# A change to a kernel

A Trainium2 kernel in Tile. Each change is traced through the code before it is run; then its result is given, and at the end why.

## The inputs

From the reference program:

~~~python
D_MODEL = 1024
BATCH = 1
SEQ = 256
DEPTH = 1
DEC_BATCH = 8
DEC_SEQ = 4
PAST_LEN = 2048
PAGE_SIZE = 128
D_CONV = D_MODEL // 2
CONV_WIDTH = 31
D_SSM = D_MODEL // 2
SSM_GROUP = 16
SSM_GROUPS = D_SSM // SSM_GROUP
SSM_STATE = 64
N_EXPERTS = 32
TOP_K = 4
D_FF = D_MODEL
SWIGLU_LIMIT = 7.0
SWIGLU_ALPHA = 1.702
DT_MIN = 1e-3
DT_MAX = 1e-1
LN_EPS = 1e-5
DN_ALPHA = (2 * DEPTH) ** 0.25
DN_BETA = (8 * DEPTH) ** -0.25
IN_COLS = 2 * D_CONV + D_SSM + 2 * D_MODEL
kernel_name = "gated_conv_s5_moe_decoder_step"
_first_inputs = setup_inputs
_narrow_inputs = setup_inputs
~~~

## The kernel

This version passes the check below. Parts that the changes do not touch are left out, as marked.

~~~python
import concourse.bass as bass
from concourse import mybir
F32 = mybir.dt.float32
I32 = mybir.dt.int32
U32 = mybir.dt.uint32
BF16 = mybir.dt.bfloat16
F32R = mybir.dt.float32r
AF = mybir.ActivationFunctionType
ALU = mybir.AluOpType
PSUM = bass.MemoryType.PSUM
P = 128
LEAD, KEEP = 2, 4
ON = {"B00": "V", "B01": "V", "B20": "V", "B21": "V", "B31": "V", "C10": "V", "C11": "V", "C20": "V", "C21": "V", "C30":
      "V", "C31": "V", "C40": "V", "C41": "V", "H2": "G", "L11": "V", "M0": "G", "M1": "G", "M2": "G", "R00": "V", "R01": "G",
      "R11": "G", "R21": "G", "R31": "G", "T00": "V", "T01": "A", "T02": "V", "T03": "A", "T10": "V", "T11": "A", "T20": "V",
      "T21": "A", "T30": "V", "T32": "V", "U01": "A", "U02": "V", "U03": "V", "U11": "A", "U12": "V", "U22": "V", "U23": "V",
      "U30": "G", "U32": "V", "W0": "V", "W2": "V", "W4": "V", "a0": "G", "a2": "G", "b01": "V", "b02": "V", "b03": "V", "b11":
      "V", "b20": "V", "b21": "V", "b22": "V", "b23": "V", "b30": "G", "b32": "G", "b33": "V", "g2": "G", "l2": "G", "l5": "G",
      "l6": "G", "m5": "V", "m7": "V", "n31": "G", "n33": "G", "n51": "G", "o0": "V", "o2": "V", "o3": "V", "o6": "V", "o7": "V",
      "p2": "G", "p6": "G", "pw4": "V", "q10": "G", "q11": "G", "q12": "G", "q15": "G", "q2": "G", "q5": "G", "q9": "G", "s1":
      "G", "sg2": "G", "sv0": "G", "x0": "V", "x1": "V", "x2": "V", "x3": "V", "y00": "A", "y10": "A", "y12": "A", "y21": "V",
      "y22": "A", "y31": "V", "z0": "V", "z1": "V", "z2": "V", "z3": "V", "z4": "V", "z6": "V"}
ORDER = """C3 w0 C2 C0 W0 C1 s0 s1 w1 W1 s2 w2 W2 s3 U0 g0 U1 U3 U2 w3 m t C4 a0 D3 W3 S0 r m D1 S1 S2 L0 D1 R0 L1 R1 m m g1 R2 a1 T m
R3 g2 D2 a2 g3 y0 a3 A1 y1 D1 F D1 A1 D8 x2 D2 m D3 x1 A1 m A2 D3 m D1 q8 e D1 A1 D1 A1 q11 A1 y2 D2 m A1 X1 D1 A1 D1 y3 D1
m q4 A1 q10 A1 D1 G0 X2 A1 q14 D1 A1 G1 A1 q9 G2 A1 q12 D1 A1 m D1 m x0 D2 A1 q15 A1 D3 A1 D2 q6 m D1 m D1 A1 D1 A1 D1 q7 D2
A1 D1 b0 q13 q2 A1 D1 A1 q0 A2 D1 G3 D1 m A1 D3 q1 D1 x3 q5 i D1 X3 A1 q3 m D1 m D1 o0 A1 D1 A1 m X0 o1 E M b1 n0 b2 o2 o3
b3 n1 n2 o4 I h0 n3 o5 n4 o6 o7 p0 p1 p2 h1 p3 p4 p5 p6 p7 p8 p9 k""".split()
MED = {"hh0": 0, "mg0": 0, "hh1": 1, "mg1": 1, "cb": 2, "mgh0": 2, "cs": 3, "mgh1": 3, "bb": 4, "H0": 4, "ge": 4, "sq": 4,
       "vh": 4, "xsq0": 4, "H1": 5, "yh": 5, "xa0": 5, "zs": 6, "rs": 6, "xa1": 6, "U": 7, "sv2": 7,
       "xsq1": 7, "b1m": 2, "v": 8, "hm0": 8, "scr": 7, "r4": 9, "yx": 9, "hm1": 9}
SBUF = 212 * 1024 - 4352
MAGIC = 12582912.0
TWO_PI = 6.283185
ALPHA = 2.0 ** 0.25
EPS = 1e-5
ENG = mybir.EngineType
# ... lines 37 to 42 stand in the diff
        self.nc, self.base, self.size, self.n = nc, nc.sbuf_top, size, 0
    def at(self, off, shape, dt, name):
        self.n += 1
        return self.nc.alloc_sbuf_tensor_at(f"{name}.{self.n}", list(shape), dt, offset=self.base + off)[:]
class Region:
    def __init__(self, mem, lo, hi):
        self.mem, self.lo, self.hi, self.tags = mem, lo, hi, {}
    def take(self, size):
        o = self.lo
        self.lo += -(-size // 32) * 32
        assert self.lo <= self.hi, (self.lo, self.hi)
        return o
    def reserve(self, tag, size, bufs=1):
        if tag not in self.tags:
            self.tags[tag] = [self.take(size) for _ in range(bufs)]
        return self.tags[tag]
    def tile(self, shape, dt, name, tag=None, bufs=1):
        size = 2 if dt == BF16 else 4
        for n in shape[1:]:
            size *= n
        o = self.reserve(tag or name, size, bufs)
        o.append(o.pop(0))
        return self.mem.at(o[-1], shape, dt, name)
class Slots:
    def __init__(self, mem, offs, words):
        self.mem, self.ready, self.words, self.held = mem, list(offs), words, {}
    def get(self, name, at=0):
        assert self.ready and name not in self.held, (name, list(self.held))
        self.held[name] = self.ready.pop(self.ready.index(at) if at else 0)
        return self.view(name, name)
    def view(self, name, new, lo=0, n=None):
# ... lines 74 to 82 stand in the diff
    def tr(name):
        return psum(name, 3, "tr")
    def small(shape, name, dt=F32, r=fp):
        return r.tile(shape, dt, name)
    o = fp.take(2240)
    early, late = (Region(fp.mem, o, o + 2240) for _ in range(2))
    def med(name, shape=(4, 288), low=None):
        n = 1
        for d in shape:
            n *= d
        t = (ms.view(name, low) if low else ms.get(name, mo[MED[name]]))[:, 0:n]
# ... lines 94 to 96 left out
    def part(name, new, i, n):
        return ms.view(name, f"{new}{i}", 288 * n * i, 288 * n).rearrange("p (a b) -> p a b", a=n)
    def h512(name):
        return fp.tile([P, 512], F32, tag="sg", bufs=2, name=name)
    def split(x, hi, lo, e=nc.vector):
        nc.scalar.copy(hi.bitcast(F32R), x)
        e.tensor_tensor(lo.bitcast(F32R), x, hi, op=ALU.subtract)
    def on(key, least="V"):
        return {"V": V, "G": g, "A": nc.scalar}[ON.get(key, least)]
    def cp(key, out, in_, least="A"):
        e = on(key, least)
        (e.copy if e is nc.scalar else e.tensor_copy)(out, in_)
    def wsplit(name, x, half, k, e):
        hi = fp.tile([P, 1024], F32, tag="hi", bufs=3, name=f"{name}h{half}")
        lo = wr.view(name, f"{name}l{half}", 1024 * half, 1024)
        split(x[:, 1024 * half:1024 * half + 1024], hi, lo, e)
        return [y.rearrange("p (k n) -> p k n", k=k) for y in (hi, lo)]
# ... lines 114 to 123 left out
    def tp(out, in_):
# ... lines 125 to 128 left out
    V = nc.vector
# ... lines 130 to 149 left out
    for nm, w in (("b_ada", 48), ("b_in", 28), ("b_dw", 4), ("conv_ln_g", 4), ("conv_ln_b", 4), ("b_pw", 8),
                  ("b_sv", 8), ("b_sg", 8), ("b_out", 8), ("ln1_g", 8), ("ln1_b", 8)):
# ... lines 152 to 191 left out
    V.tensor_scalar(kq, th, 0.15915494309189535, MAGIC, op0=ALU.mult, op1=ALU.add)
    V.tensor_scalar(kq, kq, MAGIC, None, op0=ALU.subtract)
# ... lines 194 to 196 left out
    V.tensor_scalar(ut, th, 0.15915494309189535, None, op0=ALU.mult)
    def frac(x, tmp):
        V.tensor_scalar(tmp, x, MAGIC, None, op0=ALU.add)
        V.tensor_scalar(tmp, tmp, MAGIC, None, op0=ALU.subtract)
# ... lines 201 to 232 left out
    tt(fr, fr, den.unsqueeze(1).to_broadcast([P, 2, 16]), op=ALU.mult)
# ... lines 234 to 255 left out
    G = ((slice(0, 64), slice(0, 16)), (slice(64, 128), slice(16, 32)))
# ... lines 257 to 269 left out
    tab = small([P, 2048], "tab")
# ... lines 271 to 276 left out
    nc.scalar.activation(tab, tab, AF.Sin, scale=TWO_PI)
# ... lines 278 to 282 left out
    W = [slot(f"W{i}").rearrange("p (a q) -> p a q", a=16) for i in range(2)]
# ... lines 284 to 306 left out
            on(f"C{k}{i}", "G").tensor_tensor(cld[i][:, :, k - 1], s4[:, i, o], s4[:, i, o + 1], op=ALU.subtract)
# ... lines 308 to 314 left out
        for nm in ORDER:
# ... lines 316 to 331 left out
    for nm in ORDER:
# ... lines 333 to 353 left out
        for _ in range(n):
# ... lines 355 to 394 left out
    def proj(nm, x=hx, ps=None, ks=None):
        ps = ps or psum(f"z{nm}")
        h, l, _ = ws[nm]
# ... lines 398 to 411 left out
    X = {}
    def st_s(j):
        ps = proj(f"s{j}")
# ... lines 415 to 438 left out
    def st_a(j):
        pa, sg = proj(f"a{j}"), X["sg"]
# ... lines 441 to 469 left out
        for _ in range(n):
            next(taps["D"], None)
    def st_A(n):
        for _ in range(n):
# ... lines 474 to 481 left out
        on(f"x{i}", "G").tensor_tensor(t, c, w, op=ALU.mult)
# ... lines 483 to 487 left out
    def gt(j):
# ... lines 489 to 493 left out
        ps = proj(f"q{j}")
        nc.scalar.activation(gt(j), ps, AF.Sigmoid, bias=vcol("b_in", 12 + j))
# ... lines 496 to 502 left out
    def st_S(n):
# ... lines 504 to 509 left out
        S = []
# ... lines 511 to 527 left out
    after = (slice(1, 64), slice(0, 63)), (slice(72, 73), slice(63, 64))
# ... lines 529 to 547 left out
                    on(f"R2{i}", "V" if i else "G").tensor_tensor(H[i][:, :, o], wv[:, 0, :, m], csn[:, i, :, m], op=ALU.mult)
# ... lines 549 to 583 left out
        ps, T, dg = psum("T"), X["T"], X["dg"]
# ... lines 585 to 604 left out
        ps = psum(f"y{r}")[:, 0:288].rearrange("p (j n) -> p j n", j=4)
# ... lines 606 to 636 left out
        h, l, _ = ws[f"{nm}{j - j % 2}"]
        c = slice(j % 2 * P, j % 2 * P + P)
        ps = psum(f"{nm}{j}")
# ... lines 640 to 649 left out
    lga = cst["lga"]
    def st_M(_):
        g1c, a2, b2 = md[1][:, 0:8], md[2][:, 0:8], md[1][:, 8:16]
        X.update(g1c=g1c, a2=a2, b2=b2)
# ... lines 654 to 664 left out
    def st_o(j):
# ... lines 666 to 671 left out
        pg = proj4("sg", j, X["ys"])
        sg = h512(f"sgs{j}")[:, 0:288]
        nc.scalar.activation(sg, pg, AF.Sigmoid, bias=vcol("b_sg", j))
        on(f"z{j}", "G").tensor_tensor(sg, sg, gt(8 + j), op=ALU.mult)
        pv = proj4("sv", j, X["ys"])
        V.scalar_tensor_tensor(mg(j), pv, vcol("b_sv", j), sg, op0=ALU.add, op1=ALU.mult)
        if j == 7:
            ms.free("yx", "yh")
    def st_E(_):
        st_D(100)
        st_A(100)
        fp.tags["hi"].insert(0, min(fp.tags["tap"]))
        ms.free("cb", "cs")
        X["on512"] = small([P, P], "on512", r=late2)
        g.memset(X["on512"], 1.0 / 512.0)
        g.tensor_tensor(v[0][:, :, 256:288].rearrange("p j (s i) -> p j s i", i=4), vs,
                        vcols("b_dw", 4).unsqueeze(2).unsqueeze(3).to_broadcast([P, 4, 8, 4]), op=ALU.add)
    def st_b(i):
        if i == 0:
            X["bs"] = slot("b1s")[0:32]
            nc.sync.dma_start(X["bs"], A["b1"][0])
        bs, bm = X["bs"], h512(f"bm{i}")[0:32, 0:256].bitcast(BF16)
        c = slice(512 * i, 512 * i + 512)
        for n, o in enumerate((b1h[0:32, c], bm)):
            cp(f"b{i}{n}", o, bs[:, c])
            if n:
                cp(f"b{i}2", b1h[32:64, c], bs[:, c])
            on(f"B{i}{n}", "G").tensor_tensor(bs[:, c], bs[:, c], o, op=ALU.subtract)
        cp(f"b{i}3", b1h[64:96, c], bs[:, c])
        if i == 3:
            wr.free("b1s")
    M = (P, P, 32)
    lgt = small([P, 3, 32], "lgt", r=late)
    lgb = small([P, 3, 32], "lgb", r=late)
    def st_i(_):
        wrt = X["wrt"] = small([P, 8, 32], "wrt", r=late2)
        q.dma_start(wrt, A["w_router"][0].rearrange("(k p) e -> p k e", p=P))
        X["brt"] = small([P, 32], "brt", r=late)
        q.dma_start(X["brt"], A["b_router"].to_broadcast([P, 32]))
        X["tri"] = small([P, P], "tri", r=late2)
# ... lines 712 to 717 stand in the diff
        X["bb"] = [b2[:, :, 0:1].to_broadcast([P, 8, P]), small([P, 8, 32], "b2s", r=late2)]
        g.tensor_copy(X["bb"][1].rearrange("p k (s i) -> p k s i", i=4), b2[:, :, 1:9].unsqueeze(3).to_broadcast([P, 8, 8, 4]))
        g.tensor_tensor(X["wrp"], X["wrt"], a2[:, :, 0:1].to_broadcast([P, 8, 32]), op=ALU.mult)
    def st_h(i):
        m = M[i + 1]
        for h in range(2):
            ps = psum(f"h2b{i}_{h}")
            for k in range(4):
                nc.tensor.matmul(ps[0:m, k * P:k * P + P], X["bb"][i][:, 4 * h + k], ident, start=True, stop=True)
            nc.scalar.copy(X["h2b"][0:m, i, 512 * h:512 * h + 512], ps[0:m])
        ps = psum(f"lgb{i}")
# ... lines 729 to 732 left out
    def st_n(i):
        if i == 0:
# ... lines 735 to 737 left out
            for c in (slice(0, 2), slice(2, 4)):
                tt(v[0][:, c], v[0][:, c], pmn[:, 0:288].unsqueeze(1).to_broadcast([P, 2, 288]), op=ALU.subtract)
            X["sq"] = med("sq")
            nc.scalar.activation(X["sq"], v[0], AF.Square)
        elif i == 1:
# ... lines 743 to 745 left out
            ms.free("sq")
            rs = X["rs"] = med("rs", (1, 288))[:, 0]
            nc.scalar.activation(rs, pvr[:, 0:288], AF.Sqrt, bias=cst["eps"])
        elif i == 2:
            V.reciprocal(X["rs"], X["rs"])
            X["sv2"] = med("sv2")
            for h in range(2):
                c = slice(2 * h, 2 * h + 2)
                on(f"n2{h}").tensor_tensor(v[0][:, c], v[0][:, c], X["rs"].unsqueeze(1).to_broadcast([P, 2, 288]), op=ALU.mult)
            ms.free("rs")
        elif i == 3:
# ... lines 757 to 771 left out
        ps = tr("g2")
# ... lines 773 to 776 left out
    def st_p(j):
        if j == 0:
            X["mgh"] = [med(f"mgh{i}") for i in range(2)]
            X["mgl"] = [part(f"mg{i // 4}", f"mgl{i // 4}", i % 4, 1)[:, 0] for i in range(8)]
            xa = X["xa"] = [med(f"xa{i}") for i in range(2)]
# ... lines 782 to 798 left out
    for nm in ORDER:
        do[nm[0]](int(nm[1:] or 0))
        pump()
    xa, wrt, wrp, brt, tri, h2b, g1c, a2, mgh, mgl = (X[n] for n in (
# ... lines 803 to 809 left out
    first = [psum(f"zo{j}") for j in range(3)]
# ... lines 811 to 814 left out
        ps = first[j][:, 0:288] if j < 3 else proj(f"o{j}", mp)
# ... lines 816 to 850 left out
    ps = psum("lgv")
# ... lines 852 to 855 left out
    nc.scalar.activation(rsc[:, 0:2], ps[:, 96:98], AF.Sqrt, bias=cst["eps"])
    nc.scalar.activation(rsc[0:32, 2:3], ps[0:32, 98:99], AF.Sqrt, bias=cst["eps"][0:32])
    V.reciprocal(rsc, rsc)
    for t in range(3):
        V.scalar_tensor_tensor(lgt[0:M[t], t], ps[0:M[t], 32 * t:32 * t + 32], rsc[0:M[t], t:t + 1], lgb[0:M[t], t], op0=ALU.mult, op1=ALU.add)
    for j in range(8):
        y, z = hm[j // 4][:, j % 4, 0:256], xa[j // 4][:, j % 4, 0:256]
# ... lines 863 to 866 left out
    def to_rows(t, h):
        ps, m = psum(f"th{t}_{h}"), M[t]
        for i in range(4):
            tp(ps[0:m, i * P:i * P + P], hm[h][:, i, t * P:t * P + m])
        c = slice(512 * h, 512 * h + 512)
        V.scalar_tensor_tensor(h2[0:m, t, c], ps[0:m], rsc[0:m, t:t + 1], h2b[0:m, t // 2, c], op0=ALU.mult, op1=ALU.add)
    tv8 = small([P, 3, 8], "tv8", r=late)
    ti8 = small([P, 3, 8], "ti8", U32, late)
# ... lines 875 to 879 left out
    oh = h512("oh")[:, 0:384].rearrange("p (t e k) -> p t e k", t=3, k=4)
    msk = small([P, 3, 32], "msk", r=late)
    tt(oh, iotaj[:, 0:32].unsqueeze(1).unsqueeze(3).to_broadcast([P, 3, 32, 4]),
       tf8[:, :, 0:4].unsqueeze(2).to_broadcast([P, 3, 32, 4]), op=ALU.is_equal)
    V.tensor_reduce(msk, oh, axis=mybir.AxisListType.X, op=ALU.add)
    for rr in (slice(32, 64), slice(64, 128)):
        V.memset(msk[rr, 2], 0.0)
    ps = tr("pos")[:, 0:96].rearrange("p (t e) -> p t e", t=3)
    to_rows(0, 0)
    to_rows(1, 0)
    to_rows(0, 1)
    nc.tensor.matmul(ps, tri, msk, start=True, stop=False)
    nc.tensor.matmul(ps[:, 1:3], ones[:, 0:1].to_broadcast([P, P]), msk[:, 0:1].to_broadcast([P, 2, 32]), start=False, stop=False)
    nc.tensor.matmul(ps[:, 2], ones[:, 0:1].to_broadcast([P, P]), msk[:, 1], start=False, stop=True)
    V.tensor_copy(cnt[32:33], ps[32:33, 2])
    V.scalar_tensor_tensor(posm, ps, 1.0, msk, op0=ALU.add, op1=ALU.mult)
# ... lines 896 to 901 stand in the diff
    nc.scalar.activation(rsc[32:64, 2:3], ones[32:64, 0:1], AF.Sigmoid)
    sm = small([P, 3, 1], "sm", r=late)
    V.tensor_reduce(sm, ex, axis=mybir.AxisListType.X, op=ALU.add)
    V.reciprocal(sm, sm)
    tt(ex, ex, sm.to_broadcast([P, 3, 4]), op=ALU.mult)
    tt(oh, oh, ex.unsqueeze(2).to_broadcast([P, 3, 32, 4]), op=ALU.mult)
    V.tensor_reduce(comb, oh, axis=mybir.AxisListType.X, op=ALU.add)
# ... lines 909 to 926 stand in the diff
    b1v = b1s3.rearrange("p (u c n) -> p u c n", u=2, c=4)
    todo = [(e, i) for e in range(NE) for i in range(12)]
    at = (NE - 1) * 12 + TAIL
    todo[at:at] = [(NE, i) for i in range(len(tail))]
    def load(n):
        for e, i in todo[:n]:
            t = wring.get(f"w_{e}_{i}").rearrange("p (h d) -> p h d", h=2)
            if e == NE:
                tail[i](t)
            elif i < 8:
                nc.sync.dma_start(t.rearrange("p h d -> p (h d)"), w1[e, i * P:(i + 1) * P, :])
            else:
                nc.sync.dma_start(t, w2[e, (i - 8) * 2 * P:(i - 7) * 2 * P, :].rearrange("(h p) d -> p h d", p=P))
            wt.setdefault(e, []).append(t)
        del todo[:n]
# ... lines 942 to 969 stand in the diff
        sg = at_(o_sg + 1024 * m, [P, 256], f"sg{nm}")
        nc.scalar.activation(sg, g1, AF.Sigmoid, scale=1.702)
# ... lines 972 to 978 stand in the diff
            if k in fill:
# ... lines 980 to 991 stand in the diff
        for m, (a, t) in enumerate(bs):
            for h in range(2):
                o = 256 * m + 128 * h
                nc.tensor.transpose(tp[:, o:o + P], a[:, h * P:h * P + P], ident)
        for m, (a, t) in enumerate(bs):
            nc.scalar.copy(t, tp[:, 256 * m:256 * m + 256])
    def ff2(e, b, ys, r, fill={}):
        y = bank("CBA"[b and 1 + b % 2], f"y_{e}_{b}")
        at = ats[b if b < 2 else 2 + b % 2]
        for kt in range(8):
            if kt in fill:
                fill[kt]()
            c, h = kt // 2, kt % 2
            for q in range(4):
                nc.tensor.matmul(y[32 * q:32 * q + 32, 0:256], at[:, h * P + 32 * c:h * P + 32 * c + 32],
                                 wt[e][8 + c][:, h, 256 * q:256 * q + 256], start=kt == 0, stop=kt == 7, tile_position=(0, 32 * q))
        for q in range(4):
            i, s = slice(32 * q, 32 * q + 32), slice(256 * q, 256 * q + 256)
# ... lines 1010 to 1048 stand in the diff
            u = at_(o_atx, [P, 256], f"us{nm}")
# ... lines 1050 to 1081 stand in the diff
        with tc.If(reg > 32 * b, label=f"{half}{e}_{b}"):
            if b < 5:
                hint(e, reg, half, b + 1)
            end = f(b)
            if b < 5:
                rest(e, reg, half, f, b + 1)
# ... lines 1088 to 1118 stand in the diff
            return end
        rest(e, reg, "b", f)
        return None if e + 1 == NE else tokens(e + 1)
    steps = pre()
    load(len(wring.ready))
    def step(n=1):
        for _ in range(n):
# ... lines 1126 to 1153 stand in the diff
                    nc.gpsimd.tensor_tensor(acc[:, t], acc[:, t], g[:, 0], op=ALU.mult)
                    nc.gpsimd.tensor_tensor(acc[:, t], acc[:, t], x[:, t], op=ALU.add)
                nc.gpsimd.tensor_tensor(accs, accs, g[:, 1, 256:512], op=ALU.mult)
                nc.gpsimd.tensor_tensor(accs, accs, g[:, 1, 0:256], op=ALU.add)
            if last:
                nc.gpsimd.tensor_tensor(wt[NE][0][0:64, 0], ysp[0:64], wt[NE][1][0:64, 0], op=ALU.mult)
# ... lines 1160 to 1169 stand in the diff
                final("", p1, gst, wt[NE][0][:, 0], ysp, wt[NE][1])
            if e == 0:
                step(3)
                nc.gpsimd.memset(ysp[64:128], 0.0)
def kernel_body(tc, A, O, ring):
    nc = tc.nc
    mem = Mem(nc, SBUF)
    cp = Region(mem, 0, 33 * 1024 + 512)
    with tc.tile_pool(name="dram", bufs=1, space=bass.MemoryType.DRAM) as dr:
        cc = cp.tile([P, 480], F32, name="consts")
        nc.scalar.dma_start(cc, A["params"][:, 0:480])
        ones = cp.tile([P, 4], F32, name="ones")
        nc.vector.memset(ones, 1.0)
        eps = cp.tile([P, 1], F32, name="eps")
        nc.vector.memset(eps, EPS)
        cst = {"ident": cc[:, 0:128], "iota": cc[:, 128:448], "pm32": cc[:, 448:480], "ones": ones, "eps": eps, "lga": cp.tile([P, 16], F32, name="lga")}
        o = cp.take(12288)
# ... lines 1187 to 1199 stand in the diff
        wr = Slots(mem, [cp.take(0) + 8192 * i for i in range(ring)], 2048)
        o = cp.lo + 8192 * ring
        fp, sb = Region(mem, o, SBUF), Region(mem, o, SBUF)
        mo = [fp.take(4672) for _ in range(4)]
        fp.reserve("hi", 4096, 3)
        fp.reserve("tap", 2048, 2)
        m6 = [fp.take(4672) for _ in range(6)]
        mo += [m6[i] for i in (0, 4, 5, 1, 2, 3)]
        fp.reserve("tab", 8192)
# ... lines 1209 to 1215 stand in the diff
                for n, size in sizes.items():
                    place[n] = sb.take(size)
                assert sb.lo <= end, (sb.lo, end)
                sb.lo = end
            wr.ready += [sb.take(8192) for _ in range((m6[4] - sb.lo) // 8192)]
            put(m6[4], acts=2048, accs=1024, G=1536)
# ... lines 1222 to 1228 stand in the diff
            nc.gpsimd.dma_start(b2s, A["b2"][0])
            ident = cst["ident"]
            def pre():
                ps = pm.tile([P, 512], F32, tag="m", bufs=2, name="cbt")
                for t in range(3):
                    nc.tensor.transpose(ps[0:32, t * P:t * P + P], comb[:, t, :], ident)
                cbt = mem.at(place["sg"], [96, 288], F32, "cbts")[64:96]
                nc.scalar.copy(cbt, ps[0:32, 0:288])
                for t in range(2):
                    for n in range(2):
                        ps = pm.tile([P, 512], F32, tag="sc", bufs=2, name=f"b2_{t}_{n}")
                        nc.tensor.matmul(ps, cbt[:, t * P:t * P + P], b2s[:, n * 512:n * 512 + 512], start=True, stop=True)
                        a = acc[:, t, n * 512:n * 512 + 512]
                        nc.vector.tensor_tensor(a, a, ps, op=ALU.add)
                ps = pm.tile([P, 512], F32, tag="sc", bufs=2, name="b2_s")
                for c in range(4):
                    nc.tensor.matmul(ps[32 * c:32 * c + 32, 0:256], cbt[:, 256:288], b2s[:, c * 256:c * 256 + 256],
                                     start=True, stop=True, tile_position=(64, 32 * c))
                nc.vector.tensor_tensor(accs, accs, ps[:, 0:256], op=ALU.add)
                yield
                ps = pm.tile([P, 512], F32, tag="sc", bufs=2, name="rsb")
                dg = mem.at(place["G"], [P, 3, P], F32, "dg")
                for t in range(3):
                    m = P if t < 2 else 32
                    nc.vector.tensor_scalar(dg[0:m, t, 0:m], ident[0:m, 0:m], rsc[0:m, t:t + 1], None, op0=ALU.mult)
                    nc.tensor.matmul(ps[:, t * P:t * P + m], ones[0:m, 0:1].to_broadcast([m, P]), dg[0:m, t, 0:m], start=True, stop=True)
                for j in range(8):
                    x = xa[j // 4][:, j % 4]
# ... lines 1257 to 1263 stand in the diff
                        for i in range(4):
                            nc.tensor.transpose(ps[:, i * P:i * P + P], xa[h][:, i, t * P:t * P + P], ident)
                        nc.scalar.copy(ys[:, 512 * h:512 * h + 512], ps)
                    nc.scalar.dma_start(x1d[t * P:t * P + P], ys)
                    if t:
                        break
                    ps = pm.tile([P, 512], F32, tag="m", bufs=2, name="txs")
                    xs = mem.at(place["G"], [P, 256], F32, "x1ss")
                    for j in range(8):
                        c, i = j // 2, j % 2
                        nc.tensor.matmul(ps[32 * c:32 * c + 32, i * P:i * P + P], xa[j // 4][:, j % 4, 256:288], ident,
                                         start=True, stop=True, tile_position=(0, 32 * c))
                    nc.scalar.copy(xs, ps[:, 0:256])
                    nc.scalar.dma_start(xsd, xs)
                    yield
                wr.free("xa")
            def tail_x(t):
                nc.sync.dma_start(t, x1d.rearrange("(t p) d -> p t d", t=2))
            def tail_g(t):
                nc.sync.dma_start(t[:, 0], modd[0:1, 0:1024].to_broadcast([P, 1024]))
                nc.sync.dma_start(t[:, 1, 0:256], xsd)
                for c in range(4):
                    n = slice(256 * c, 256 * c + 256)
                    nc.sync.dma_start(t[32 * c:32 * c + 32, 1, 256:512], modd[1:9, n].unsqueeze(1).to_broadcast([8, 4, 256]))
                    for i, w in enumerate(("ln2_g", "ln2_b")):
                        nc.sync.dma_start(t[32 * c:32 * c + 32, 1, 512 + 256 * i:768 + 256 * i], A[w][:, n].to_broadcast([32, 256]))
            lnt = mem.at(h2off, [P, 2, 1024], F32, "lnt")
            yp = O["y_prompt"].rearrange("b (t p) d -> p (b t) d", p=P)
            H = [slice(0, 512), slice(512, 1024)]
            def ln_rows():
                for i, n in enumerate(("ln2_g", "ln2_b")):
                    nc.sync.dma_start(lnt[:, i], A[n].to_broadcast([P, 1024]))
            def psum(name, tag):
                return pm.tile([P, 512], F32, tag=tag, bufs=1 + (len(tag) > 1), name=name)
            def first(nm):
                p1 = [psum(f"s1{h}{nm}", "AB"[h]) for h in range(2)]
                for h in range(2):
                    nc.tensor.matmul(p1[h], ident, acc[:, 1, H[h]], start=True, stop=False)
                return p1
            def final(nm, p1, gst, ysg, ys, g):
# ... lines 1304 to 1326 left out
                ss = psum(f"ss{nm}", "D")
                for c in range(4):
                    nc.tensor.matmul(ss[32 * c:32 * c + 32, 0:256], gst[:, 256:288], ys[:, c * 256:c * 256 + 256],
                                     start=True, stop=True, tile_position=(0, 32 * c))
                for h in range(2):
                    share(1, h, p1[h], False)
                V.tensor_scalar(m4, cst["pm32"].unsqueeze(1).to_broadcast([P, 4, 32]), 0.25, None, op0=ALU.mult)
                m4 = m4.rearrange("p c n -> p (c n)")
                for h in range(2):
                    V.tensor_tensor(acc[:, 0, H[h]], acc[:, 0, H[h]], p0[h], op=ALU.add)
                    V.bn_stats(sts[0][:, h], acc[:, 0, H[h]])
                V.bn_aggr(mvs[0][:, 0:2], sts[0])
                r0 = rstd(mvs[0], mvs[0][:, 1:2])
                V.tensor_tensor(u, ss[:, 0:256], g[:, 1, 256:512], op=ALU.mult)
                r0()
                for h in range(2):
                    norm_p(acc[:, 0, H[h]], acc[:, 0, H[h]], mvs[0], lnt[:, 0, H[h]], lnt[:, 1, H[h]], h == 0)
                V.tensor_tensor(accs, accs, u, op=ALU.add)
                V.bn_stats(sq[:, 0:6], accs)
                V.bn_aggr(sq[:, 8:10], sq[:, 0:6])
                mm = psum(f"fm{nm}", "sc")
# ... lines 1348 to 1355 left out
                V.scalar_tensor_tensor(sq[:, 11:12], sq[:, 10:11], sq[:, 10:11], sq[:, 9:10], op0=ALU.mult, op1=ALU.add)
                mm = psum(f"fv{nm}", "sc")
                nc.tensor.matmul(mm[:, 0:1], m4, sq[:, 11:12], start=True, stop=True)
                r1()
                r2 = rstd(mv, mm[:, 0:1])
                norm(acc[:, 1, H[0]], p1[0], mvs[1], lnt[:, 0, H[0]], lnt[:, 1, H[0]])
                r2()
                norm(acc[:, 1, H[1]], p1[1], mvs[1], lnt[:, 0, H[1]], lnt[:, 1, H[1]])
                norm(accs, accs, mv, g[:, 1, 512:768], g[:, 1, 768:1024])
# ... lines 1365 to 1371 stand in the diff
_OUT = [('y_prompt', (1, 256, 1024)), ('y_sample', (128, 256)), ('states', (128, 2, 16, 9)),
        ('conv_s', (128, 4, 8, 30)), ('conv_p', (128, 4, 30))]
_RING = 12
def _layout(I):
    import numpy as np
    f = np.float32
    def cols(v):
        return v.reshape(-1, 128).T
    def gp(v):
        return v.reshape(16, 128).T
    c = np.concatenate([I['c_prompt'], I['c_sample']])
# ... lines 1383 to 1385 left out
    parts = [np.eye(128), np.broadcast_to(np.arange(320), (128, 320)), np.tile(np.eye(32), (4, 1)),
             np.triu(np.ones((128, 128)), 1),
             c.T.reshape(8, 128, 9).transpose(1, 0, 2).reshape(128, 72),
             gp(I['lam_re'][0]), gp(I['lam_im'][0]), gp(np.repeat(I['log_dt'][0], 64)), np.tile(I['d_skip'][0].reshape(16, 32).T, (4, 1))]
# ... lines 1390 to 1392 left out
    x = np.concatenate([I['x_prompt'][0], I['x_sample'].reshape(32, 1024)])
    w = I['w_in'][0]
    sel = [np.arange(1024, 1280), np.arange(1280, 1536)]
    sel += [np.concatenate([np.arange(j * 128, j * 128 + 128), np.arange(512 + j * 128, 640 + j * 128)]) for j in range(4)]
    sel += [np.arange(1536 + 256 * j, 1792 + 256 * j) for j in range(8)]
    L = {n: I[n] for n in _RAW}
    L['params'] = np.concatenate([p.astype(f) for p in parts], 1)
    L['xT'] = x.T.reshape(8, 128, 288).transpose(1, 0, 2)
    L['scT'] = I['state_conv'][0].reshape(240, 4, 128).transpose(2, 1, 0)
    L['w_in'] = np.stack([w[:, s].reshape(8, 128, 2, 128).transpose(1, 2, 0, 3).reshape(128, 2048) for s in sel])
# ... lines 1403 to 1405 left out
    return {n: np.ascontiguousarray(a, dtype=f) for n, a in L.items()}
def _unlayout(R):
    import numpy as np
    st = R['states'].reshape(2, 64, 2, 16, 9).transpose(2, 4, 3, 0, 1).reshape(2, 9, 32, 64)
    cs = R['conv_s'].transpose(2, 3, 1, 0).reshape(1, 8, 30, 512)
    cp = R['conv_p'].transpose(2, 1, 0).reshape(1, 1, 30, 512)
    c = np.ascontiguousarray
    return (R['y_prompt'], c(R['y_sample'].reshape(4, 8, 4, 256).transpose(1, 2, 0, 3)).reshape(8, 4, 1024), c(cp), c(st[0:1, 0:1]), c(st[1:2, 0:1]), c(cs), c(st[0:1, 1:]), c(st[1:2, 1:]))
def kernel(**inputs):
# ... lines 1415 to 1419 left out
    arrays, A, O = {}, {}, {}
    for name, a in _layout({n: np.asarray(v) for n, v in inputs.items()}).items():
        arrays[f"in_{name}_dram"] = a
        A[name] = nc.dram_tensor(f"in_{name}_dram", a.shape, mybir.dt.from_np(a.dtype), kind="ExternalInput").ap()
    for name, shape in _OUT:
        O[name] = nc.dram_tensor(f"out_{name}_dram", shape, F32, kind="ExternalOutput").ap()
# ... lines 1426 to 1429 left out
~~~

## The check

Each version is built for the chip and then run in the instruction-level simulator with its race detector on. The run must end, and the outputs must be finite and agree with the reference within bounds. A version can fail by a data race, a semaphore race, a deadlock, NaN or inf, wrong values, a read of memory that it has not written, or a refusal by the build. The simulator fills memory that was never written with NaN and refuses most reads of bytes that still belong to an earlier tile. Tile gives a tile its slot at its first write; tiles of one tag take their slots in the order in which the code first writes them, while other ready work may be reordered; a deadlock over slots is found when the kernel is built.

## Change 1, to the kernel above

~~~diff
--- before.py
+++ after.py
@@ -37,6 +37,7 @@
 NE = 32
 NB = 9
 TAIL = 0
+NONE = 512
 class Mem:
     def __init__(self, nc, size):
         nc.alloc_sbuf_tensor("sbuf", (P, size // 4), F32, side="right")
@@ -74,9 +75,10 @@
         return self.mem.at(self.held[name] + 4 * lo, (P, n or self.words), F32, new)
     def free(self, *names):
         self.ready += [self.held.pop(n) for n in names]
-def front(tc, A, O, cst, wr, mo, ms, fp, pm, hp, hl, h2, comb, posm, cnt, modd, rsc, b1h):
+def front(tc, A, O, cst, wr, mo, ms, fp, pm, hp, hl, h2, h2d, cm, posm, cnt, modd, rsc, b1h):
     nc = tc.nc
     ident, iotaj, ones = cst["ident"], cst["iota"], cst["ones"]
+    comb = cm[:, :, :, 0]
     slot = wr.get
     def psum(name, bufs=4, tag="mm"):
         return pm.tile([P, 512], F32, tag=tag, bufs=bufs, name=name)
@@ -712,6 +714,11 @@
         q.dma_start(X["tri"], A["params"][:, 480:608])
     def st_I(_):
         g.memset(lgt, 0.0)
+        pid = h512("pid")[:, 0:P]
+        g.tensor_tensor(pid, ident, iotaj[:, 0:P], op=ALU.mult)
+        V.tensor_reduce(pid[:, 0:1], pid, axis=mybir.AxisListType.X, op=ALU.add)
+        for t in range(3):
+            g.tensor_scalar(cm[:, t, :, 1], pid[:, 0:1].to_broadcast([P, 32]), 1.0, float(P * t - NONE), op0=ALU.mult, op1=ALU.add)
         X["wrp"] = small([P, 8, 32], "wrp", r=late2)
         a2, b2 = X["a2"], X["b2"]
         X["h2b"] = fp.tile([P, 2, 1024], F32, "h2b", "tab")
@@ -896,6 +903,8 @@
     V.tensor_scalar(posm, posm, -1.0, None, op0=ALU.add)
     for t, h in ((1, 1), (2, 0), (2, 1)):
         to_rows(t, h)
+    for t in range(3):
+        g.dma_start(h2d[t * P:t * P + M[t]], h2[0:M[t], t])
     ex = small([P, 3, 4], "ex", r=late)
     tt(ex, tv8[:, :, 0:4], tv8[:, :, 0:1].to_broadcast([P, 3, 4]), op=ALU.subtract)
     nc.scalar.activation(ex, ex, AF.Exp)
@@ -909,18 +918,21 @@
     for rr in (slice(32, 64), slice(64, 128)):
         V.memset(comb[rr, 2], 0.0)
     return xa, lga
-def moe(tc, sb, wring, pm, ident, iotaj, h2, comb, posm, cnt, b1s3, sel, place, acc, accs, w1, w2, tail, pre, ln_rows, first, final):
+def moe(tc, sb, wring, pm, ident, iotaj, h2, h2d, h2off, cm, posm, cnt, b1s3, sel, place, acc, accs, w1, w2, tail, pre, ln_rows, first, final):
     nc = tc.nc
     engs = [ENG.PE, ENG.DVE, ENG.Activation]
+    with_pool = engs + [ENG.Pool]
     def at_(o, shape, name):
         return sb.mem.at(o, shape, F32, name)
     def bank(tag, name):
         return pm.tile([P, 512], F32, tag=tag, bufs=1, name=name)
-    o_ac, o_s, o_g1, o_sg, o_ht, o_yp, o_y1, o_g, o_gst, o_ac2, o_htx, o_atx = (
-        place[n] for n in ("acts", "S", "g1", "sg", "ht", "ysp", "y1", "G", "gst", "acts2", "htx", "atx"))
+    o_ac, o_g1, o_sg, o_ht, o_yp, o_y1, o_g, o_gst, o_ac2, o_atx, o_tab = (
+        place[n] for n in ("acts", "g1", "sg", "ht", "ysp", "y1", "G", "gst", "acts2", "atx", "tab"))
     acts = [at_(o + 1024 * j, [P, 256], f"acts{2 * i + j}") for i, o in enumerate((o_ac, o_ac2, o_ac2 + 2048)) for j in range(2)]
     ats = [at_(o + 1024 * j, [P, 256], f"at{2 * i + j}") for i, o in enumerate((o_sg, o_atx)) for j in range(2)]
-    hts = [at_(o, [P, 4, P], f"ht{i}") for i, o in enumerate((o_ht, o_htx))]
+    gs, gsx = (at_(h2off + 4096 * i, [P, 1024], f"gs{i}") for i in range(2))
+    ht, htx = at_(o_ht, [P, 8, P], "ht"), at_(h2off + 8192, [P, 8, P], "htx")
+    tabs = [(t[:, 0:2], t[:, 2:3].bitcast(U32)) for t in (at_(o_tab + 32 * i, [P, 3], f"tab{i}") for i in range(4))]
     ysp = at_(o_yp, [P, 1024], "ysp")
     ysx = at_(o_y1, [P, 1024], "ysx")
     wt = {}
@@ -942,28 +954,42 @@
     def done(e, ks):
         wring.free(*(f"w_{e}_{k}" for k in ks))
         load(len(ks))
-    def onehot(e, p):
-        s = at_(o_sg if p else o_s, [P, 3, 64], f"S_{e}_{p}")
-        nc.vector.tensor_tensor(s, iotaj[:, p * 64:p * 64 + 64].unsqueeze(1).to_broadcast([P, 3, 64]),
-                                posm[:, :, e:e + 1].to_broadcast([P, 3, 64]), op=ALU.is_equal)
+    def onehot(e, lo=None):
+        s = at_(o_g, [P, 3, P], f"S_{e}_{lo}")
+        if lo is None:
+            o, bc = s.rearrange("p t (n s) -> p t n s", n=2), [P, 3, 2, 64]
+            i, x = iotaj[:, 0:64].unsqueeze(1).unsqueeze(2), posm[:, :, e:e + 2].unsqueeze(3)
+        else:
+            o, bc = s, [P, 3, P]
+            i, x = iotaj[:, lo:lo + P].unsqueeze(1), posm[:, :, e:e + 1]
+        nc.vector.tensor_tensor(o, i.to_broadcast(bc), x.to_broadcast(bc), op=ALU.is_equal)
         return s
-    def gather_mm(e, p, s):
-        nm = f"_{e}_{p}"
-        g = pm.tile([P, 512], F32, tag="m", bufs=2, name=f"ga{nm}")
+    def lists(e, s, tab, pair):
+        nm, n = f"_{e}_{pair}", 4 if pair else 2
+        (tf, ti), ps = tab, pm.tile([P, 512], F32, tag="m", bufs=2, name=f"li_{e}_{pair}")
         for t in range(3):
-            for c in range(2):
-                nc.tensor.matmul(g[64 * c:64 * c + 64, :], s[:, t, :], h2[:, t, c * 512:c * 512 + 512],
-                                 start=t == 0, stop=t == 2, tile_position=(0, 64 * c))
-        gs = at_(o_g1, [P, 512], f"gs{nm}")
-        nc.scalar.copy(gs, g)
-        return gs
-    def gather_tr(e, p, gs):
-        ht = hts[p > 0]
-        tp = pm.tile([P, 4, P], F32, tag="m", bufs=2, name=f"gt_{e}_{p}")
-        for h in range(4):
-            nc.tensor.transpose(tp[:, h], gs[:, h * P:h * P + P], ident)
-        nc.scalar.copy(ht, tp)
-        return ht
+            nc.tensor.matmul(ps[:, 0:n], s[:, t], cm[:, t].rearrange("p e c -> p (e c)")[:, 2 * e:2 * e + n], start=t == 0, stop=t == 2)
+        nc.vector.tensor_scalar(tf[:, 0:1], ps[:, 1:2], float(NONE), None, op0=ALU.add)
+        nc.vector.tensor_copy(ti, tf[:, 0:1])
+        for i in range(2) if pair else ():
+            nc.vector.tensor_copy(tf[64 * i:64 * i + 64, 1:2], ps[64 * i:64 * i + 64, 2 * i:2 * i + 1])
+        if not pair:
+            nc.vector.tensor_copy(tf[:, 1:2], ps[:, 0:1])
+    def fetch(g, tab):
+        nc.gpsimd.indirect_dma_start(out=g, out_offset=None, in_=h2d, in_offset=bass.IndirectOffsetOnAxis(ap=tab[1], axis=0),
+                                     bounds_check=287, oob_is_err=False)
+    def columns(nm):
+        for h in range(2):
+            tp = pm.tile([P, 4, P], F32, tag="m", bufs=2, name=f"gt{nm}_{h}")
+            for i in range(4):
+                nc.tensor.transpose(tp[:, i], gs[:, P * (4 * h + i):P * (4 * h + i) + P], ident)
+            (nc.vector.tensor_copy if h else nc.scalar.copy)(ht[:, 4 * h:4 * h + 4], tp)
+    def columns_x(nm, m):
+        r = slice(64 * m, 64 * m + 64)
+        tp = pm.tile([P, 8, 64], F32, tag="m", bufs=2, name=f"gt{nm}")
+        for k in range(8):
+            nc.tensor.transpose(tp[:, k], gsx[r, P * k:P * k + P], ident[r, r])
+        nc.scalar.copy(htx[:, :, r], tp)
     def silu(nm, a, g, m=0):
         g1 = at_(o_g1 + 1024 * m, [P, 256], f"g1{nm}")
         nc.vector.tensor_scalar_min(g1, g[:, 0:256], 7.0)
@@ -972,7 +998,7 @@
         nc.vector.tensor_scalar(a, g[:, 256:512], -7.0, 7.0, op0=ALU.max, op1=ALU.min)
         nc.vector.scalar_tensor_tensor(a, a, 1.0, g1, op0=ALU.add, op1=ALU.mult)
         nc.vector.tensor_tensor(a, a, sg, op=ALU.mult)
-    def ff1_mm(e, ht, r, w, outs, fill={}):
+    def ff1_mm(e, h, w, outs, fill={}):
         for c, (o, tp) in enumerate(outs):
             nc.tensor.matmul(o, sel[0:96, e:e + 1].to_broadcast([96, w]), b1v[0:96, :, c, :], start=True, stop=False, tile_position=tp)
         for k in range(8):
@@ -980,12 +1006,12 @@
                 fill[k]()
             wk = wt[e][k].rearrange("p u (c n) -> p c u n", c=4)
             for c, (o, tp) in enumerate(outs):
-                nc.tensor.matmul(o, ht[:, k % 4, 64 * (k // 4) + r:64 * (k // 4) + r + w], wk[:, c], start=False, stop=k == 7,
-                                 tile_position=tp)
+                nc.tensor.matmul(o, h[:, k], wk[:, c], start=False, stop=k == 7, tile_position=tp)
     def ff1(e, b, fill={}):
         gu = bank("ABC"[b and 1 + b % 2], f"gu_{e}_{b}")
         outs = [(gu[32 * c:32 * c + 32, :].rearrange("p (u n) -> p u n", u=2), (0, 32 * c)) for c in range(4)]
-        ff1_mm(e, hts[b > 1], 32 * (b % 2), 32, outs, fill)
+        h = htx[:, :, 32 * b - 64:32 * b - 32] if b > 1 else ht[:, :, 64 * (e % 2) + 32 * b:64 * (e % 2) + 32 * b + 32]
+        ff1_mm(e, h, 32, outs, fill)
         silu(f"_{e}_{b}", acts[b], gu, b % 2)
     def act_tr(nm, bs, tag="D"):
         tp = bank(tag, f"at{nm}")
@@ -1010,39 +1036,24 @@
             if e + 1 == NE and b < 2:
                 nc.vector.tensor_tensor(wt[NE][0][r:r + 32, 0, s], y[i, 0:256], wt[NE][1][i, 0, s], op=ALU.mult)
             (nc.vector.tensor_copy if q % 2 and b else nc.scalar.copy)(ys[r:r + 32, s], y[i, 0:256])
-    def gates_a(o, e, p, n):
-        nm = f"_{e}_{p}_{n}"
-        ne, np = (n, 1) if p == 0 else (1, n)
-        g = at_(o, [P, 3, n, 64], f"G{nm}")
-        bc = [P, 3, n, 64]
-        io = iotaj[:, p * 64:p * 64 + 64 * np].rearrange("p (n s) -> p n s", n=np).unsqueeze(1).to_broadcast(bc)
-        def per(x):
-            return x[:, :, e:e + ne].unsqueeze(3).to_broadcast(bc)
-        nc.vector.tensor_tensor(g, io, per(posm), op=ALU.is_equal)
-        nc.vector.tensor_tensor(g, g, per(comb), op=ALU.mult)
+    def gates(o, nm, tab):
+        g = at_(o, [P, 288], f"gst{nm}")
+        nc.vector.tensor_scalar(g, iotaj[:, 0:288], tab[0][:, 0:1], tab[0][:, 1:2], op0=ALU.is_equal, op1=ALU.mult)
         return g
-    def gates_b(o, nm, g, n):
-        W = 64 * n
-        gp = pm.tile([P, 512], F32, tag="m", bufs=2, name=f"gp{nm}")
-        for t in range(3):
-            nc.tensor.transpose(gp[0:W, t * P:t * P + P], g[:, t].rearrange("p e s -> p (e s)"), ident)
-        gst = at_(o, [P, 288], f"gst{nm}")
-        nc.scalar.copy(gst[0:W], gp[0:W, 0:288])
-        return gst
-    def scatter(nm, gst, ys, W, gated=False):
+    def scatter(nm, gst, ys, gated=False):
         for t in range(2):
             for n in range(2):
                 sc = pm.tile([P, 512], F32, tag="sc", bufs=2, name=f"sc{nm}_{t}_{n}")
-                nc.tensor.matmul(sc, gst[0:W, t * P:t * P + P], ys[0:W, n * 512:n * 512 + 512], start=True, stop=True)
+                nc.tensor.matmul(sc, gst[:, t * P:t * P + P], ys[:, n * 512:n * 512 + 512], start=True, stop=True)
                 a = acc[:, t, n * 512:n * 512 + 512]
                 if gated:
-                    u = at_(o_htx, [P, 512], f"u{nm}_{t}_{n}")
+                    u = at_(o_g1, [P, 512], f"u{nm}_{t}_{n}")
                     nc.vector.tensor_tensor(u, sc, wt[NE][1][:, 0, n * 512:n * 512 + 512], op=ALU.mult)
                     sc = u
                 nc.vector.tensor_tensor(a, a, sc, op=ALU.add)
         ss = pm.tile([P, 512], F32, tag="sc", bufs=2, name=f"ss{nm}")
         for c in range(4):
-            nc.tensor.matmul(ss[32 * c:32 * c + 32, 0:256], gst[0:W, 256:288], ys[0:W, c * 256:c * 256 + 256],
+            nc.tensor.matmul(ss[32 * c:32 * c + 32, 0:256], gst[:, 256:288], ys[:, c * 256:c * 256 + 256],
                              start=True, stop=True, tile_position=(0, 32 * c))
         ss = ss[:, 0:256]
         if gated:
@@ -1050,32 +1061,34 @@
             nc.vector.tensor_tensor(u, ss, wt[NE][1][:, 1, 256:512], op=ALU.mult)
             ss = u
         nc.vector.tensor_tensor(accs, accs, ss, op=ALU.add)
-    def more(e, reg, p):
-        nm = f"_{e}_{p}"
-        ht = gather_tr(e, p, gather_mm(e, p, onehot(e, p)))
-        gu = [bank("BC"[m], f"gu{nm}_{m}") for m in range(2)]
-        ff1_mm(e, ht, 0, 64, [(gu[c // 2][64 * (c % 2):64 * (c % 2) + 64, :].rearrange("p (u n) -> p u n", u=2), (0, 64 * (c % 2)))
-                              for c in range(4)])
-        for m in range(2):
-            silu(f"{nm}_{m}", ats[2 + m], gu[m], m)
-        act_tr(nm, list(zip(ats[2:], ats[:2])))
-        gst = gates_b(o_atx, nm, gates_a(o_g1, e, p, 1), 1)
-        y = bank("B", f"y{nm}")
-        for kt in range(8):
-            c, h = kt // 2, kt % 2
+    def more(e, reg):
+        nm, tab = f"_{e}_m", tabs[3]
+        lists(e, onehot(e, 192), tab, 0)
+        fetch(gsx, tab)
+        def part(m):
+            columns_x(f"{nm}{m}", m)
+            gu = [bank("BC"[i], f"gu{nm}{m}_{i}") for i in range(2)]
+            ff1_mm(e, htx[:, :, 64 * m:64 * m + 64], 64,
+                   [(gu[c // 2][64 * (c % 2):64 * (c % 2) + 64, :].rearrange("p (u n) -> p u n", u=2), (0, 64 * (c % 2))) for c in range(4)])
+            for i in range(2):
+                silu(f"{nm}{m}_{i}", ats[2 + i], gu[i], i)
+            act_tr(f"{nm}{m}", list(zip(ats[2:], ats[:2])))
+            y = bank("B", f"y{nm}{m}")
+            for kt in range(8):
+                c, h = kt // 2, kt % 2
+                for q in range(2):
+                    nc.tensor.matmul(y[64 * q:64 * q + 64, :], ats[c // 2][:, h * P + 64 * (c % 2):h * P + 64 * (c % 2) + 64],
+                                     wt[e][8 + c][:, h, 512 * q:512 * q + 512], start=kt == 0, stop=kt == 7, tile_position=(0, 64 * q))
             for q in range(2):
-                nc.tensor.matmul(y[64 * q:64 * q + 64, :], ats[c // 2][:, h * P + 64 * (c % 2):h * P + 64 * (c % 2) + 64],
-                                 wt[e][8 + c][:, h, 512 * q:512 * q + 512], start=kt == 0, stop=kt == 7, tile_position=(0, 64 * q))
-        for q in range(2):
-            nc.scalar.copy(ysx[0:64, 512 * q:512 * q + 512], y[64 * q:64 * q + 64, :])
-        scatter(nm, gst, ysx, 64, e + 1 == NE)
-        if 64 * p + 64 < 32 * NB:
-            with tc.If(reg > 64 * p + 64):
-                more(e, reg, p + 1)
+                nc.scalar.copy(ysx[64 * m:64 * m + 64, 512 * q:512 * q + 512], y[64 * q:64 * q + 64, :])
+        part(0)
+        with tc.If(reg > 256):
+            part(1)
+        scatter(nm, gates(o_atx, nm, tab), ysx, e + 1 == NE)
     def hint(e, reg, half, b):
         tc.mark_branch_hint_location(f"{half}{e}_{b}", hint=reg > 32 * b, engines=engs)
     def tokens(e):
-        reg = nc.values_load(cnt[32:33, e:e + 1], engines=engs, min_val=0, max_val=288)
+        reg = nc.values_load(cnt[32:33, e:e + 1], engines=with_pool, min_val=0, max_val=288)
         hint(e, reg, "a", 1)
         return reg
     def rest(e, reg, half, f, b=1):
@@ -1088,31 +1101,24 @@
             if end:
                 end()
     def ph1(e, reg):
-        ss = {}
         def f(b):
-            if b in (1, 3):
-                ss[b // 2 + 1] = onehot(e, b // 2 + 1)
-            else:
-                if b < 5:
-                    gather_tr(e, b // 2, gather_mm(e, b // 2, ss.pop(b // 2)))
+            if b in (2, 4):
+                columns_x(f"_{e}_{b}", b // 2 - 1)
             ff1(e, b)
             if b == 5:
                 with tc.If(reg > 192):
-                    more(e, reg, 3)
+                    more(e, reg)
         rest(e, reg, "a", f)
         hint(e, reg, "b", 1)
         ff1(e, 0, {5: lambda: act_tr(f"_{e}_1", [(acts[1], ats[1])])})
     def ph2(e, reg):
-        gs = []
         def f(b):
             end, fill = None, {}
-            if b == 1:
-                gs.append(gates_a(o_g, e, 1, 2))
             if b == 2:
-                nm, gst = f"_{e}_x", []
-                fill[2] = lambda: gst.append(gates_b(o_g, nm, gs.pop(), 2))
+                nm = f"_{e}_x"
+                gst = gates(o_g, nm, tabs[2])
                 def end():
-                    scatter(nm, gst[0], ysx, P, e + 1 >= NE)
+                    scatter(nm, gst, ysx, e + 1 >= NE)
             if b < 5:
                 fill[4] = lambda: act_tr(f"_{e}_{b + 1}", [(acts[b + 1], ats[2 + (b + 1) % 2])])
             ff2(e, b, *((ysp, 64 * (e % 2) + 32) if b == 1 else (ysx, 32 * b - 64)), fill)
@@ -1126,28 +1132,38 @@
             if "xa" in wring.held and next(steps, 0) == 0:
                 load(1)
     with tc.manual_schedule(engines={ENG.PE, ENG.DVE, ENG.Activation, ENG.Pool}):
-        gather_tr(0, 0, gather_mm(0, 0, onehot(0, 0)))
-        for t in (acc, accs, ysp[0:64], ysx, *acts[1:]):
+        s = onehot(0)
+        for h in range(2):
+            g = pm.tile([P, 512], F32, tag="m", bufs=2, name=f"ga{h}")
+            for t in range(3):
+                nc.tensor.matmul(g, s[:, t], h2[:, t, 512 * h:512 * h + 512], start=t == 0, stop=t == 2)
+            (nc.vector.tensor_copy if h else nc.scalar.copy)(gs[:, 512 * h:512 * h + 512], g)
+        columns("_0")
+        lists(0, s, tabs[0], 1)
+        lists(0, onehot(0, 64), tabs[2], 0)
+        for t in (gsx, acc, accs, ysp[0:64], ysx, *acts[1:]):
             nc.gpsimd.memset(t, 0.0)
+        fetch(gsx, tabs[2])
         reg = tokens(0)
         for e in range(NE):
-            last = e + 1 == NE
+            last, j = e + 1 == NE, e // 2
             if not last:
-                s = onehot(e + 1, 0)
+                s = onehot(e + 1, 64)
             ph1(e, reg)
             done(e, range(8))
             if e % 2 == 0 and e:
-                scatter(f"_{e}", gst, ysp, P)
+                scatter(f"_{e}", gst, ysp)
             reg = ph2(e, reg)
-            gates = e == 1 or e and e % 2 == 0
-            if gates:
-                ga = gates_a(o_g, e - e % 2, 0, 2)
+            if not last:
+                lists(e + 1, s, tabs[2], 0)
+                fetch(gsx, tabs[2])
+            if e == 1 or e and e % 2 == 0:
+                gst = gates(o_gst, f"_{e}", tabs[j % 2])
             if e:
                 step()
-            if not last:
-                gs = gather_mm(e + 1, 0, s)
-            if gates:
-                gst = gates_b(o_gst, f"_{e}", ga, 2)
+            if e % 2 == 0 and e + 2 < NE:
+                lists(e + 2, onehot(e + 2), tabs[(j + 1) % 2], 1)
+                fetch(gs, tabs[(j + 1) % 2])
             if e == NE - 2:
                 x, g = wt[NE]
                 for t in range(2):
@@ -1160,10 +1176,10 @@
                 ln_rows()
             act_tr(f"_{e}", [(acts[0], ats[0])])
             if last:
-                nc.scalar.activation(at_(o_s, [P, 1], "sqrt"), ident[:, 0:1], AF.Sqrt)
+                nc.scalar.activation(at_(o_g, [P, 1], "sqrt"), ident[:, 0:1], AF.Sqrt)
                 p1 = first("")
-            else:
-                gather_tr(e + 1, 0, gs)
+            elif e % 2:
+                columns(f"_{e + 1}")
             ff2(e, 0, ysp, 64 * (e % 2))
             done(e, range(8, 12))
             if last:
@@ -1187,13 +1203,15 @@
         hp, hl = ([mem.at(o + 2304 * i, [P, 2, 288], F32, f"{n}{i}") for i in range(4)] for n in ("hp", "hl"))
         h2off = o
         h2 = mem.at(h2off, [P, 3, 1024], F32, "h2")
-        comb = cp.tile([P, 3, 32], F32, name="comb")
+        cm = cp.tile([P, 3, 32, 2], F32, name="cm")
+        comb = cm[:, :, :, 0]
         posm = cp.tile([P, 3, 32], F32, name="posm")
         cnt = cp.tile([P, 32], I32, name="cnt")
         sel = cp.tile([P, 32], BF16, name="sel")
         nc.vector.tensor_copy(sel, cc[:, 448:480])
         rsc = cp.tile([P, 3], F32, name="rsc")
         b1h = cp.tile([P, 2048], BF16, name="b1h")
+        h2d = dr.tile([288, 1024], F32, name="h2d")
         modd = dr.tile([9, 1024], F32, name="modd")
         x1d = dr.tile([256, 1024], F32, name="x1d")
         xsd = dr.tile([P, 256], F32, name="xsd")
@@ -1209,7 +1227,7 @@
         ms = Slots(mem, mo, 1168)
         with tc.tile_pool(name="fps", bufs=1, space=PSUM) as pm:
             with tc.manual_schedule(engines={ENG.PE, ENG.DVE, ENG.Activation, ENG.Pool}):
-                xa, lga = front(tc, A, O, cst, wr, mo, ms, fp, pm, hp, hl, h2, comb, posm, cnt, modd, rsc, b1h)
+                xa, lga = front(tc, A, O, cst, wr, mo, ms, fp, pm, hp, hl, h2, h2d, cm, posm, cnt, modd, rsc, b1h)
         with tc.tile_pool(name="mps", bufs=1, space=PSUM) as pm:
             place = {}
             def put(end, **sizes):
@@ -1222,7 +1240,7 @@
             wr.ready.append(sb.take(8192))
             wr.get("xa", m6[4])
             put(m6[5] + 4672, gst=1152)
-            put(SBUF, acts2=4096, htx=2048, atx=2048, acc=8192, ysp=4096, S=768, y1=4096, g1=2048, ht=2048, sg=2048, dm=64)
+            put(SBUF, acts2=4096, atx=2048, acc=8192, ysp=4096, y1=4096, g1=2048, ht=4096, sg=2048, tab=128)
             acc = mem.at(place["acc"], [P, 2, 1024], F32, "acc")
             accs = mem.at(place["accs"], [P, 256], F32, "accs")
             b2s = mem.at(place["ysp"], [96, 1024], F32, "b2")[64:96]
@@ -1257,7 +1275,7 @@
                     nc.vector.tensor_tensor(x, x, ps[:, 0:288], op=ALU.mult)
                     nc.gpsimd.tensor_scalar(x, x, lga[:, j:j + 1], lga[:, 8 + j:9 + j], op0=ALU.mult, op1=ALU.add)
                 yield
-                ys = mem.at(place["htx"], [P, 1024], F32, "x1s")
+                ys = mem.at(place["acts2"], [P, 1024], F32, "x1s")
                 for t in range(2):
                     for h in range(2):
                         ps = pm.tile([P, 512], F32, tag="m", bufs=2, name=f"tx{t}_{h}")
@@ -1365,7 +1383,7 @@
                 for t, h in ((0, 0), (1, 0), (1, 1), (0, 1)):
                     nc.scalar.dma_start(yp[:, t, H[h]], acc[:, t, H[h]])
                 nc.scalar.dma_start(O["y_sample"], accs)
-            moe(tc, sb, wr, pm, ident, cst["iota"], h2, comb, posm, cnt, b1h, sel, place, acc, accs,
+            moe(tc, sb, wr, pm, ident, cst["iota"], h2, h2d, h2off, cm, posm, cnt, b1h, sel, place, acc, accs,
                 A["w1"][0], A["w2"][0], [tail_x, tail_g], pre, ln_rows, first, final)
 _RAW = ['x_prompt', 'x_sample', 'w_ada', 'w_router', 'b_router',
         'w1', 'b1', 'w2', 'b2', 'ln2_g', 'ln2_b']
~~~

### Trace

1. Hunks in order.
 - `NONE = 512` is new.
 - `front` takes `h2d` and `cm`; `comb = cm[:, :, :, 0]` becomes strided.
 - `st_I` builds `pid` (tag `sg`) and fills `cm[:, t, :, 1]`.
 - Three Pool DMAs write `h2` to `h2d`.
 - `moe` lays `gs`, `gsx`, `htx` over `h2`'s bytes and adds four `tabs`.
 - `onehot` moves from `o_s`/`o_sg` to `o_g`.
 - `lists`, `fetch`, `columns`, `columns_x` replace the gather matmuls. `gates` replaces the transposed gates.
 - `more` handles slots 192 to 319 in two parts.
 - `tokens` loads the count on Pool also.
 - The main loop is reordered; `x1s` moves to `acts2`; the space plan changes.

2. Space. `cm` is 3·32·2·4 = 768 bytes against 384, so the later region starts 384 bytes higher. The constants now end at 1920+32+32+64+12288+768+384+128+64+32+4096 = 19808. Twelve ring slots of 8192 put the region at 118112. The offset of `m6[4]` is 4·4672+12288+4096+4·4672 = 53760. Six slots (49152) leave 4608, and 2048+1024+1536 fills that exactly. Then 8192+1152 = 9344 fills two blocks of 4672. The last `put` starts at 181216 and has 31520 bytes up to 212736. It asks 4096+2048+8192+4096+4096+2048+4096+2048+128 = 30848, which fits. The front's own total cannot be formed, because its small tiles are left out. Likewise lines 1304 to 1326, which might name a removed place, are unseen.

3. Who fills `cm`? `pid` is `ident * iota`, reduced along the free axis to the partition number. `float(P * t - NONE)` makes column 1 token−512, for all 128 partitions and all t. Column 0 comes from `V.tensor_reduce(comb, oh...)`, with `V.memset(comb[rr, 2], 0.0)` for the unused rows. `pid` takes one `sg` slot and is consumed in `st_I`; `o4` before it has consumed its own. The reads are covered.

4. `lists`, pair 0: `S` column 64n+s marks the token at slot s of expert n. `ps[:, 1:2]` is token−512 or 0; adding 512 gives a token or 512. Column 1 holds the same ids for every expert, so it serves both halves. The gates come from columns 0 and 2 by halves. For the last pair, e=30, the slice is 60:64, inside 64. An empty row has index 512, above `bounds_check=287`, and leaves old bytes. Those are finite: `gs` is written whole by the first gather and `gsx` by a memset. Their gate row is zero since 512 is outside `iotaj[:, 0:288]`.

5. Does overlaying `h2` spoil the first gather? The copy for h=0 writes `gs[:, 0:512]`, which is `h2[:, 0, 0:512]`; the matmuls for h=1 read columns 512:1024. `gsx` is cleared after both, and `htx` is written only later. The DMAs to `h2d` precede these writes in the code, and Tile tracks that dependence. This closes.

6. `tabs` rotation. e=0 writes `tabs[1]` for pair 2. e=1 reads `tabs[0]` for pair 0. e=2 reads `tabs[1]`, then fills `tabs[0]` for pair 4. e=28 (j=14) fills `tabs[1]` for pair 30, and e=30 (j=15) reads it. `tabs[2]` is read in `ph2(e)` and rewritten after it. `columns` runs at odd e after `ph1(e)` has finished with `ht`. All consistent.

7. Operands. The indirect gather is on Pool, the engine the Trainium skill's DMA page gives for indirect transfers. No new Pool instruction names PSUM. `tp` of 8·64 fp32 is one 2 KiB bank. `columns_x` with `ident[r, r]` starts both operands at the same partition. `x1s` in `acts2` is written by `step`, after `ph2` has consumed `acts[2:]`. No illegal operand is visible.

8. Lifetime of `s`. The loop says `s = onehot(e + 1, 64)`, then `ph1(e, reg)`, then `reg = ph2(e, reg)`, and only then `lists(e + 1, s, tabs[2], 0)`. `onehot` places it at `s = at_(o_g, [P, 3, P], ...)`: 1536 bytes of `G`. Is `G` untouched in between? In `ph2`, at b=2: `gst = gates(o_g, nm, tabs[2])`, a [P, 288] tile at the same `o_g`, 1152 bytes. It covers `s[:, 0]`, `s[:, 1]` and 32 columns of `s[:, 2]`. `more` does it too, through `onehot(e, 192)`, when reg exceeds 192. Formerly `S` had its own 768 bytes at `o_s`, which is gone.

9. Hand trips. If expert e has at most 64 tokens, b=2 is skipped under `tc.If(reg > 32 * b)` and `s` survives. If it has, say, 80, `G` holds expert e's scatter gates when `lists(e + 1, ...)` uses it as the stationary operand. The id column of `tabs[2]` is then 512 plus a gate-weighted sum of token−512, not a token number. Ordering of the writes does not help: it makes the PE read the overwritten bytes every time. The fetch then takes wrong or no rows.

10. Does it reach an output? `tabs[2]` and `gsx` for e+1 are used only in the blocks b≥2 of e+1, so e+1 needs more than 64 tokens as well. Values stay finite. The mean count is 288·4/32 = 36, but 256 prompt tokens share one modulation (`b2[:, :, 0:1]` is broadcast to all of them), which pushes a common offset into the router. Adjacent experts above 64 are plausible, not certain; the actual counts cannot be derived here.

11. Remaining places. In `more`, `gates(o_atx)` follows the last use of `ats[2:]`. Part 1 skipped leaves finite rows with zero gates. `ln_rows` overwrites `gs` and `gsx` only once no further fetch remains.

12. Weighing. The build checks that can be totalled pass, and ordering follows tracked bytes. The one real fault is `s` living in `G` across `ph2`, overwritten by the gates of expert e. It harms results when two neighbouring experts both exceed 64 tokens, and would then show as finite wrong values. The forecast is wrong values, with a sizable chance that the drawn routing never exposes it.

Verdict before the run: it gives wrong values (chance of passing: 40 in 100).

### Result

The version read memory that it had not written, or went out of bounds.

~~~text
RuntimeError: Attempt to read data for sbuf tensor S_8_64.654_9682 (id: 660) accessed memory that's potentially conflicting with
  - gst_7_x.685_10309 (line 47, 
~~~

## Why change 1 failed

Another version passed the same check. Against the failing version:

~~~diff
--- before.py
+++ after.py
@@ -932,7 +932,7 @@
     ats = [at_(o + 1024 * j, [P, 256], f"at{2 * i + j}") for i, o in enumerate((o_sg, o_atx)) for j in range(2)]
     gs, gsx = (at_(h2off + 4096 * i, [P, 1024], f"gs{i}") for i in range(2))
     ht, htx = at_(o_ht, [P, 8, P], "ht"), at_(h2off + 8192, [P, 8, P], "htx")
-    tabs = [(t[:, 0:2], t[:, 2:3].bitcast(U32)) for t in (at_(o_tab + 32 * i, [P, 3], f"tab{i}") for i in range(4))]
+    tabs = [(t[:, 0:2], t[:, 2:3].bitcast(U32)) for t in (at_(o_tab + 32 * i, [P, 3], f"tab{i}") for i in range(5))]
     ysp = at_(o_yp, [P, 1024], "ysp")
     ysx = at_(o_y1, [P, 1024], "ysx")
     wt = {}
@@ -1062,7 +1062,7 @@
             ss = u
         nc.vector.tensor_tensor(accs, accs, ss, op=ALU.add)
     def more(e, reg):
-        nm, tab = f"_{e}_m", tabs[3]
+        nm, tab = f"_{e}_m", tabs[4]
         lists(e, onehot(e, 192), tab, 0)
         fetch(gsx, tab)
         def part(m):
@@ -1116,7 +1116,7 @@
             end, fill = None, {}
             if b == 2:
                 nm = f"_{e}_x"
-                gst = gates(o_g, nm, tabs[2])
+                gst = gates(o_g, nm, tabs[2 + e % 2])
                 def end():
                     scatter(nm, gst, ysx, e + 1 >= NE)
             if b < 5:
@@ -1153,14 +1153,14 @@
             done(e, range(8))
             if e % 2 == 0 and e:
                 scatter(f"_{e}", gst, ysp)
+            if not last:
+                lists(e + 1, s, tabs[2 + (e + 1) % 2], 0)
+                fetch(gsx, tabs[2 + (e + 1) % 2])
             reg = ph2(e, reg)
-            if not last:
-                lists(e + 1, s, tabs[2], 0)
-                fetch(gsx, tabs[2])
+            if e:
+                step()
             if e == 1 or e and e % 2 == 0:
                 gst = gates(o_gst, f"_{e}", tabs[j % 2])
-            if e:
-                step()
             if e % 2 == 0 and e + 2 < NE:
                 lists(e + 2, onehot(e + 2), tabs[(j + 1) % 2], 1)
                 fetch(gs, tabs[(j + 1) % 2])
@@ -1240,7 +1240,7 @@
             wr.ready.append(sb.take(8192))
             wr.get("xa", m6[4])
             put(m6[5] + 4672, gst=1152)
-            put(SBUF, acts2=4096, atx=2048, acc=8192, ysp=4096, y1=4096, g1=2048, ht=4096, sg=2048, tab=128)
+            put(SBUF, acts2=4096, atx=2048, acc=8192, ysp=4096, y1=4096, g1=2048, ht=4096, sg=2048, tab=160)
             acc = mem.at(place["acc"], [P, 2, 1024], F32, "acc")
             accs = mem.at(place["accs"], [P, 256], F32, "accs")
             b2s = mem.at(place["ysp"], [96, 1024], F32, "b2")[64:96]
~~~

The message names a read of `S_8_64` conflicting with `gst_7_x`. `s = onehot(e + 1, 64)` at e=7 builds `S_8_64` in `o_g` before `ph1`. Its only reader, `lists(e + 1, s, tabs[2], 0)`, stands after `reg = ph2(e, reg)`. Inside `ph2`, block b=2 runs `gst = gates(o_g, nm, tabs[2])`, a [P, 288] tile `gst_7_x` at the same offset: 1152 of `s`'s 1536 bytes. When `lists` then reads `s`, those bytes belong to a later tile and the read is refused.

The repair moves `lists` and `fetch` above `ph2`, so `s` is consumed before `gates` takes `G`. Because `ph2(e)` still needs expert e's list, the table alternates as `tabs[2 + e % 2]`, `more` moves to `tabs[4]`, and `tab` grows to 160. This cures the reported fault. It leaves the other overwriter: `s` is still built before `ph1(e)` and read after it, and `more`, which `ph1` calls when reg exceeds 192, still writes `onehot(e, 192)` at `o_g`. The passing run suggests that no expert before the last had that many tokens.

On a chip, an expert with more than 64 tokens runs b=2, and the matmul would take gate values for the one-hot. By the code, the ids for the next expert come out wrong; outputs suffer if that expert also exceeds 64 (not run).

The trace in hindsight. Steps 8 and 9 found the fault, but step 12 named the wrong outcome. Step 9 said "it makes the PE read the overwritten bytes every time" and followed the bytes into finite wrong values.

Step 10 compounded this by asking whether two neighbouring experts both exceed 64 tokens. The refusal needs only one such expert before the last, a weaker condition, so 40 was too high. Its counts could not be derived, though the step itself argued for skewed routing.

Step 8 rightly lists `onehot(e, 192)` in `more` as a second overwriter when reg exceeds 192, though the message does not name it. Step 12 dropped it by calling `s` in `G` across `ph2` the one real fault: `more` runs inside `ph1`, and the repair does not remove that overlap. The space sums recount correctly.

To carry over. When a change gives two named tiles one offset and holds one across a call, look inside the call's conditional blocks for a write to that offset; under this check most later reads by the old name, a matmul's operand as here among them, are refused before any wrong value is compared.
